# A change to a kernel

A Trainium2 kernel in raw Bass for eight cores. Each change is traced through the code before it is run; then its result is given, and at the end why.

## The inputs

From the reference program:

~~~python
D_MODEL = 2048
BATCH = 1
SEQ = 8192
DEPTH = 1
MEM_LEN = 256
HEAD_DIM = 128
N_CONV_GROUPS = 4
CONV_W = N_CONV_GROUPS * HEAD_DIM
CONV_K = 31
N_FOX_HEADS = 8
FOX_W = N_FOX_HEADS * HEAD_DIM
N_MEM_HEADS = 4
MEM_W = N_MEM_HEADS * HEAD_DIM
MIX_W = CONV_W + FOX_W + MEM_W
Q_BLOCK = 128
EPS = 1e-6
FORGET_BIAS_INIT = 2.0
SPLITS = (
    CONV_W,
    2 * CONV_W,
    3 * CONV_W,
    3 * CONV_W + FOX_W,
    3 * CONV_W + 2 * FOX_W,
    3 * CONV_W + 3 * FOX_W,
    3 * CONV_W + 3 * FOX_W + N_FOX_HEADS,
    3 * CONV_W + 4 * FOX_W + N_FOX_HEADS,
    3 * CONV_W + 4 * FOX_W + N_FOX_HEADS + MEM_W,
)
D_IN = 3 * CONV_W + 4 * FOX_W + N_FOX_HEADS + 2 * MEM_W
def setup_inputs(seed: int = 0) -> dict:
    key = jax.random.key(seed)
    ks = jax.random.split(key, 16)
    n = jax.random.normal
    f32 = jnp.float32
    return {
        "x": n(ks[0], (BATCH, SEQ, D_MODEL), f32),
        "mem": n(ks[1], (BATCH, MEM_LEN, D_MODEL), f32),
        "norm_g": 1.0 + 0.05 * n(ks[2], (DEPTH, D_MODEL), f32),
        "mem_norm_g": 1.0 + 0.05 * n(ks[3], (DEPTH, D_MODEL), f32),
        "w_in": n(ks[4], (DEPTH, D_MODEL, D_IN), f32) * D_MODEL ** -0.5,
        "b_f": FORGET_BIAS_INIT + 0.1 * n(ks[5], (DEPTH, N_FOX_HEADS), f32),
        "conv_w": n(ks[6], (DEPTH, CONV_K, CONV_W), f32) * CONV_K ** -0.5,
        "conv_b": 0.02 * n(ks[7], (DEPTH, CONV_W), f32),
        "conv_ln_g": 1.0 + 0.05 * n(ks[8], (DEPTH, CONV_W), f32),
        "conv_ln_b": 0.02 * n(ks[9], (DEPTH, CONV_W), f32),
        "w_conv_pw": n(ks[10], (DEPTH, CONV_W, CONV_W), f32) * CONV_W ** -0.5,
        "w_mem_kv": n(ks[11], (DEPTH, D_MODEL, 2 * MEM_W), f32) * D_MODEL ** -0.5,
        "w_out": n(ks[12], (DEPTH, MIX_W, D_MODEL), f32) * MIX_W ** -0.5,
        "final_g": 1.0 + 0.05 * n(ks[13], (D_MODEL,), f32),
    }
~~~

## The kernel

This version passes the check below. Parts that the changes do not touch are left out, as marked.

~~~python
from contextlib import ExitStack
import numpy as np
import ml_dtypes
import concourse.bass as bass
import concourse.mybir as mybir
from concourse.bass_utils import run_bass_kernel_spmd
F32 = mybir.dt.float32
BF16 = mybir.dt.bfloat16
AF = mybir.ActivationFunctionType
ALU = mybir.AluOpType
AX = mybir.AxisListType
NCORES = 8
S = 8192
D = 2048
NJ = 8
H = 8
DIN = 6664
EPS = 1e-6
SCALE = 128.0 ** -0.5
C_A, C_B, C_G = 0, 512, 1024
C_Q, C_K, C_V, C_F, C_FG, C_MQ, C_MG = 1536, 2560, 3584, 4608, 4616, 5640, 6152
NEG = -1.0e30
NCH = 16
LAG = 3
NPB = 6
GW = 256
WGROUPS = [("b", 0), ("a", 0), ("b", 1), ("a", 1), ("mq", 0), ("mk", 0), ("mq", 1), ("mk", 1), ("fg", 0), ("mv", 0), ("fg", 1), ("mv", 1),
           ("fg", 2), ("fg", 3), ("mg", 0), ("mg", 1), ("q", 0), ("q", 1), ("q", 2), ("q", 3), ("g", 0), ("g", 1)]
MOVING = ("fg", "mg", "mv")
VG = ((0, 384), (384, 384), (768, 264))
BASE = 16640
A_CONST = BASE
A_Q = BASE + 5120
A_WK = A_Q + 16384
A_WV = A_WK + 32768
A_X0 = A_WV + 33024
A_X1 = A_X0 + 16384
A_KT = A_X1 + 16384
A_V = A_KT + 16384
A_O = A_V + 16512
A_P = A_O + 33024
A_GT = A_P + 4096
A_YB = A_GT + 2048
A_XP = A_YB + 2048
A_SM = A_XP + 12288
A_END = 229344
class Order:
    def __init__(self, sem):
        self.sem = sem
        self.n = 0
    def inc(self, inst):
        inst.then_inc(self.sem, 1)
        self.n += 1
        return self.n
def pieces_of(c):
    g = c // 2
    live = NJ - g
    if live <= 4:
        return [(g, live)]
    a = (live + 1) // 2
    return [(g, a), (g + a, live - a)]
def ticks_of(c):
    return [(h, p, kt) for h in range(H) for p in range(len(pieces_of(c))) for kt in range(4)]
def slots_of(n):
# ... lines 65 to 71 left out
    if n == NCH:
        for j in range(NJ):
            for ncg in range(4):
                proj += [(2 * 512, ("W", j, ncg, part)) for part in range(8)]
# ... lines 76 to 82 left out
    for cost, slot in proj:
# ... lines 84 to 88 left out
        if slot[0] == "W":
            _, j, ncg, part = slot
            if (j, ncg, part) == (4, 3, 7):
                out.append(("YR", NJ - 1))
            if j == 5 and part in (3, 7):
                out.append(("YD", NJ - 1, 2 * ncg + part // 7))
            if (j, ncg, part) == (6, 1, 3):
                out.append(("Y", NJ - 1))
            if j >= 1 and (ncg, part) == (0, 5):
                out.append(("FN", j - 1))
# ... lines 99 to 123 left out
    if n == NCH:
        out.append(("FN", NJ - 1))
    return out
SLOTS = [slots_of(n) for n in range(NCH + 1)]
TICKS = [ticks_of(c) for c in range(NCH)]
TB = [sum(len(TICKS[i]) for i in range(c)) for c in range(NCH + 1)]
AB = [TB[c] // 4 for c in range(NCH + 1)]
GI = {}
# ... lines 132 to 139 left out
def ybank(g):
    return (GI[("V", 2 * g + 3, 3, 0)] if g < NJ - 1 else GI[("W", 6, 1)]) + 1
def diag_no(c, u):
    return 32 * c + sum(1 for t in TICKS[c][:u] if t[1] == 0)
def wide_no(c, u):
    n = sum(32 for i in range(c) if pieces_of(i)[0][1] > 1)
    return n + (sum(1 for t in TICKS[c][:u] if t[1] == 0) if pieces_of(c)[0][1] > 1 else 0)
def build_nc():
    nc = bass.Bass("TRN2", target_bir_lowering=False)
    def din(name, shape, dt=F32):
        return nc.dram_tensor(name, list(shape), dt, kind="ExternalInput").ap()
    x_all = din("x_all", [S, D])
    xT_d = din("x_t", [NCH, 128, 16, 512])
    x_own = din("x_own", [NJ * 128, D])
    x_halo = din("x_halo", [256, D])
    mem = din("mem", [256, D])
# ... lines 156 to 171 left out
    out = nc.dram_tensor("out", [NJ * 128, D], F32, kind="ExternalOutput").ap()
    gscr = nc.dram_tensor("gscr", [NJ, 128, 1024], BF16, kind="Internal").ap()
    ycscr = nc.dram_tensor("ycscr", [128, 4, 1024], BF16, kind="Internal").ap()
    ymscr = nc.dram_tensor("ymscr", [128, 4, 1024], BF16, kind="Internal").ap()
    es = ExitStack()
    with es:
        def sem(name):
            return es.enter_context(nc.semaphore(name))
        def at(name, shape, dt, off):
            size = int(np.prod(shape[1:])) * (4 if dt == F32 else 2)
            assert off % 32 == 0 and BASE <= off and off + size <= A_END, (name, off, size)
            return nc.alloc_sbuf_tensor_at(name, list(shape), dt, offset=off)
        def ps(scope, name, shape, dt):
            return scope.enter_context(nc.psum_tensor(name, list(shape), dt))
        def wrows(src, a, b, c0, ncols):
            return src[a * 128:b * 128, c0:c0 + ncols].rearrange("(k p) c -> p k c", p=128)
# ... lines 188 to 202 left out
        V = [at(f"V_{i}", [128, 4, H, 129], BF16, A_V + 8256 * i) for i in range(2)]
# ... lines 204 to 212 left out
        def square(e, q):
            t, half, it = q // 2, q % 2, 16 + q if q < 8 else 32 + q
            e.wait_ge(d_xp[it % 3], 16 * (it // 3 + 1))
            e.activation(out=xp[it % 3][:], in_=xp[it % 3][:], func=AF.Square,
                         accum_out=ssq[:, t // 4 % 2, 2 * (t % 4) + half:2 * (t % 4) + half + 1]).then_inc(s_xsq, 1)
        d_xT = [sem("d_xT0"), sem("d_xT1")]
        def rstd_of(e, c):
            e.wait_ge(s_ss, c + 1)
            e.activation(out=lnv[:], in_=ssum[:], func=AF.Ln, bias=cst[:, 0:1], scale=1.0 / D).then_inc(s_rl, 1)
            e.wait_ge(s_rl, c + 1)
            e.activation(out=rstd4[:, c, :], in_=lnv[:], func=AF.Exp, scale=-0.5).then_inc(s_rstd, 1)
        def sum_of(e, c):
            e.wait_ge(s_xsq, 8 * c + 8)
            s_ = ssq[:, c % 2, :].rearrange("p (i two) -> p i two", two=2)
            e.tensor_tensor(out=ssum[:], in0=s_[:, :, 0], in1=s_[:, :, 1], op=ALU.add).then_inc(s_ss, 1)
        p2 = ExitStack()
        with p2:
# ... lines 230 to 232 left out
            hb = [at(f"hb_{i}", [128, D], BF16, A_X1 + 4096 * i) for i in range(4)]
            acc = at("acc_1", [128, 4, 1024], F32, A_X1)
            ycT = at("ycT_1", [128, 4, 1024], BF16, A_X1)
            hTo = at("hTo_1", [128, 16, 1024], BF16, A_O)
            wb = [at(f"wb_{i}", [128, 16, GW], BF16, (A_KT, A_KT + 8192, A_Q, A_Q + 8192, A_X0, A_X0 + 8192)[i]) for i in range(6)]
            hTh = at("hTh_1", [128, 16, 256], BF16, A_V)
            gfs = [at(f"gfs_{i}", [128, NJ, GW], BF16, A_V + 4096 * i) for i in range(2)]
            ymem = at("ymem_1", [128, NJ, 512], BF16, A_V)
            mean = at("mean_1", [128, 1024], F32, A_WK + 28672)
            rstd = at("rstd_1", [128, 1024], F32, A_WK + 16384)
            hmT = at("hmT_1", [128, 16, 256], BF16, A_V + 8256)
            gmem = at("gmem_1", [128, NJ, 512], BF16, A_V + 8256)
            u2T = at("u2T_1", [128, 4, 1024], BF16, A_V + 8256)
            uext = at("uext_1", [128, 4, NJ, 160], F32, A_WK)
            mqT = at("mqT_1", [128, 4, 1024], BF16, A_WK + 20480)
            ymT = at("ymT_1", [128, 4, 1024], BF16, A_WK + 20480)
# ... lines 249 to 271 left out
            s_omm, s_oevA, s_oevV = sem("s_omm"), sem("s_oevA"), sem("s_oevV")
            s_cv, s_lsq, s_ls, s_lv, s_lrt = sem("s_cv"), sem("s_lsq"), sem("s_ls"), sem("s_lv"), sem("s_lrt")
            s_u2, s_mvone = sem("s_u2"), sem("s_mvone")
            s_ms, s_mex, s_mpv, s_mrec, s_ym = sem("s_ms"), sem("s_mex"), sem("s_mpv"), sem("s_mrec"), sem("s_ym")
            NTL = 12
            def tile_src(t):
                if t < 8:
                    return x_own[t * 128:(t + 1) * 128, :]
                if t < 10:
                    return x_halo[(t - 8) * 128:(t - 7) * 128, :]
                return mem[(t - 10) * 128:(t - 9) * 128, :]
            def tile_dst(t, half):
                k = slice(half * 8, half * 8 + 8)
                if t < 8:
                    return hTo[:, k, t * 128:(t + 1) * 128]
                if t < 10:
                    return hTh[:, k, (t - 8) * 128:(t - 7) * 128]
                return hmT[:, k, (t - 10) * 128:(t - 9) * 128]
            def tr_evac(t, half):
                return (s_trA if t % 2 == 0 else s_trV), (t // 2) * 2 + half + 1
            groups = WGROUPS
            accs = []
            oslots = []
            def put(kind, wi, t, qc):
                oslots.append(("A", len(accs)))
                accs.append((kind, wi, groups[wi][1] if wi is not None else 0, t, qc))
            def put_group(wi):
                kind = groups[wi][0]
                if kind in ("fg", "mg"):
                    for j in range(NJ):
                        put(kind, wi, j, 0)
                elif kind in ("mk", "mv"):
                    for t in range(2):
                        put(kind, wi, t, 0)
                else:
                    for ct in range(2):
                        for qc in range(3 if kind in "ab" else 2):
                            put(kind, wi, ct, qc)
            oslots += [("N", 0), ("N", 1), ("T", 0), ("N", 2), ("N", 3), ("T", 1), ("T", 2), ("T", 3), ("N", 4), ("N", 5)]
            put("b", 0, 0, 0)
            oslots += [("T", 4), ("N", 6)]
            put("b", 0, 1, 0)
            oslots += [("T", 5), ("N", 7)]
            put("a", 1, 0, 0)
            oslots += [("T", 6)]
            put("a", 1, 1, 0)
            oslots += [("T", 7), ("N", 8)]
            put("b", 0, 0, 1)
            oslots += [("N", 9)]
            put("b", 0, 1, 1)
            put("a", 1, 0, 1)
            oslots += [("T", 8)]
            put("a", 1, 1, 1)
            oslots += [("T", 9)]
            put("b", 2, 0, 0)
            put("b", 2, 0, 1)
            for t in range(2):
                put("b", 0, t, 2)
            for t in range(2):
                put("a", 1, t, 2)
            oslots.append(("FV", 0))
            put("b", 2, 1, 0)
            oslots += [("CV", 0, 6), ("FV", 1), ("N", 10)]
            put("b", 2, 1, 1)
            oslots += [("FV", 2), ("N", 11)]
            put("b", 2, 0, 2)
            put("b", 2, 1, 2)
            oslots += [("T", 10), ("T", 11)]
            fv, fs = 3, 0
            for t in range(2):
                for qc in range(3):
                    put("a", 3, t, qc)
                    if (t, qc) in ((0, 1), (1, 0), (1, 1)):
                        oslots.append(("FV", fv))
                        fv += 1
            for wi in range(4, 16):
                kind = groups[wi][0]
                n0 = len(oslots)
                put_group(wi)
                behind = {"mq": (1, 3), "fg": (2, 5), "mg": (2, 5)}.get(kind, ())
                if wi == 13:
                    behind = (1, 3, 5, 7)
                tail = oslots[n0:]
                del oslots[n0:]
                for n, slot in enumerate(tail):
                    oslots.append(slot)
                    if n in behind:
                        if fv < 16:
                            oslots.append(("FV", fv))
                            fv += 1
                        else:
                            oslots.append(("S0", fs))
                            fs += 1
            assert (fv, fs) == (16, 8), (fv, fs)
            oslots.append(("MS", 0))
            fk = 0
            for r in range(16):
                put("q", 16 + r // 4, r // 2 % 2, r % 2)
                oslots.append(("MP", r))
                if r % 2 == 1 and r < 15:
                    oslots.append(("MS", r // 2 + 1))
                if r == 4:
                    oslots.append(("LS",))
                if r in (5, 7):
                    for qc in range(2):
                        put("lm" if r == 5 else "lq", None, 0, qc)
                if r in (9, 11):
                    oslots.append(("SR", (r - 9) // 2))
                if r == 8:
                    oslots.append(("RS",))
                if r >= 12:
                    oslots.append(("U", r - 12))
                if r >= 10:
                    oslots.append(("FK", fk))
                    fk += 1
            for j in range(NJ):
                put("ymt", None, j, 0)
            for i in range(8):
                put("g", 20 + i // 4, i // 2 % 2, i % 2)
                oslots.append(("FK", fk))
                fk += 1
                if i < 4:
                    oslots.append(("US", i))
            for i in range(8):
                put("pw", None, i // 2, i % 2)
                if i in (3, 7):
                    oslots.append(("FK", fk))
                    fk += 1
            assert fk == 16
            wbuf = [wi % 6 if wi < 18 else wi % 2 for wi in range(len(groups))]
            wold = [max([v for v in range(wi) if wbuf[v] == wbuf[wi]], default=None) for wi in range(len(groups))]
            wfill = [sum(wbuf[v] == wbuf[wi] for v in range(wi + 1)) for wi in range(len(groups))]
            NACC = len(accs)
            last_of = [max(n for n, a in enumerate(accs) if a[1] == wi) + 1 for wi in range(len(groups))]
            ev_of = []
            nA = nV = 0
            for a in accs:
                if a[0] in ("a", "lm", "lq", "pw"):
                    nV += 1
                    ev_of.append((s_oevV, nV))
                else:
                    nA += 1
                    ev_of.append((s_oevA, nA))
            def nacc(kind):
                return max(n for n, a in enumerate(accs) if a[0] == kind) + 1
            def nev(kind):
                return ev_of[nacc(kind) - 1]
            def udst(ct, qc):
                return uext[:, ct, 4 * qc:4 * qc + 4, 32:160] if qc < 2 else uext[:, ct, :, 0:32]
            def usrc(pm_, qc):
                return pm_[:, 0:512].rearrange("p (j t) -> p j t", t=128) if qc < 2 else pm_[:, 0:256].rearrange("p (j t) -> p j t", t=32)
            KROW = [0, 1, 2, 3, 4, 5, 6, 7, 8, 9, 14, 15, 10, 11, 12, 13]
            def item_done(it):
                if it < 16:
                    return s_fdA, it + 1
                if it < 24:
                    return s_xsq, it - 16 + 1
                if it < 40:
                    return s_fdA, it - 24 + 17
                return s_xsq, it - 32 + 1
            def item_of(q):
                return 16 + q if q < 8 else 32 + q
            def ring_load(e, it, src):
                if it >= 3:
                    e.wait_ge(*item_done(it - 3))
                e.dma_start(out=xp[it % 3][:], in_=src).then_inc(d_xp[it % 3], 16)
            def x_piece(q):
                return x_all[q // 2 * 128:(q // 2 + 1) * 128, q % 2 * 1024:(q % 2 + 1) * 1024]
            def p2_sync(e):
                for t in range(NTL):
                    if t >= 4:
                        e.wait_ge(s_h, t - 3)
                    if t == 0:
                        e.dma_start(out=ident[:], in_=ident_d).then_inc(d_ident, 16)
# ... lines 446 to 465 left out
            def p2_gpsimd(e):
                def load_half(wi, h):
                    e.dma_start(out=wb[wbuf[wi]][:, 8 * h:8 * h + 8, :], in_=w_pack[wi, :, 8 * h:8 * h + 8, :]).then_inc(d_wb[wbuf[wi]][h], 16)
                def load(wi):
                    if wold[wi] is not None:
                        e.wait_ge(s_omm, last_of[wold[wi]])
                    for h in range(2):
                        load_half(wi, h)
                def load_x0(a):
                    e.dma_start(out=xT[0][:, a:a + 8, :], in_=xT_d[0, :, a:a + 8, :]).then_inc(d_xT[0], 16)
# ... lines 476 to 492 left out
            def p2_tensor(e):
                for slot in oslots:
# ... lines 495 to 532 left out
                    elif slot[0] == "A":
                        mi = slot[1]
                        kind, wi, gi, t, qc = accs[mi]
                        pm_ = pmo[mi % 4]
                        if wi is not None:
                            w_ = wb[wbuf[wi]]
                            w_t = w_[:].rearrange("p k c -> p (k c)").rearrange("p (t k c) -> p t k c", t=2, k=16)
                            d_w = d_wb[wbuf[wi]]
                            first_use = all(a[1] != wi for a in accs[:mi])
                            if kind in MOVING:
                                if first_use:
                                    e.wait_ge(d_w[0], 16 * wfill[wi])
                            elif all(a[1] != wi or a[3] != t for a in accs[:mi]):
                                e.wait_ge(d_w[t], 16 * wfill[wi])
                        if mi >= 4:
                            e.wait_ge(*ev_of[mi - 4])
                        if kind == "b" and qc < 2:
                            e.wait_ge(*tr_evac(4 * qc + 2, 1))
# ... lines 551 to 554 left out
                        if kind == "mk":
                            e.wait_ge(*tr_evac(10, 1))
                            e.wait_ge(*tr_evac(11, 1))
                        if kind == "ymt":
                            if t == 0:
                                e.wait_ge(s_ym, 32)
                            for hh in range(4):
                                inst = e.transpose(out=pm_[:].bitcast(BF16)[:, hh * 128:(hh + 1) * 128], in_=ymem[:, t, hh * 128:(hh + 1) * 128], identity=ident[:])
                        elif kind == "lm":
                            e.wait_ge(s_ls, 3)
                            inst = e.matmul(out=pm_[:], lhsT=ones_f[:], rhs=mean[:, qc * 512:(qc + 1) * 512], start=True, stop=True)
                        elif kind == "lq":
                            e.wait_ge(s_ls, 6)
                            inst = e.matmul(out=pm_[:], lhsT=ones_f[:], rhs=uflat[:, qc * 512:(qc + 1) * 512], start=True, stop=True)
                        elif kind == "pw":
# ... lines 570 to 575 left out
                        else:
                            for k in range(16):
                                if kind in MOVING and first_use and k == 8:
                                    e.wait_ge(d_w[1], 16 * wfill[wi])
                                if kind in ("fg", "mg"):
                                    inst = e.matmul(out=pm_[:, 0:GW], lhsT=hTo[:, k, t * 128:(t + 1) * 128], rhs=w_[:, k, :], start=(k == 0), stop=(k == 15))
                                elif kind == "mk":
# ... lines 583 to 591 left out
            def p2_scalar(e):
                e.wait_ge(s_cst, 3)
                for slot in oslots:
# ... lines 595 to 616 left out
                    elif slot[0] == "S0":
                        square(e, slot[1])
                    elif slot[0] == "FV":
                        k = slot[1]
                        if k in (0, 3, 7):
# ... lines 622 to 626 left out
                    elif slot[0] == "FK":
                        k = slot[1]
                        it = 24 + k
                        if k == 0:
                            e.wait_ge(s_omm, nacc("lq"))
                        if k == 8:
                            e.wait_ge(s_lv, 12)
# ... lines 634 to 638 left out
                    elif slot[0] == "LS":
                        e.wait_ge(s_cv, 124)
                        for ct in range(4):
                            e.activation(out=uflat[:, ct * 1024:(ct + 1) * 1024], in_=acc[:, ct, :], func=AF.Square).then_inc(s_lsq, 1)
                    elif slot[0] == "RS":
                        rstd_of(e, 0)
                    elif slot[0] == "SR":
                        qc = slot[1]
                        sl = slice(qc * 512, (qc + 1) * 512)
                        e.wait_ge(*ev_of[nacc("lq") - 2 + qc])
                        e.activation(out=rstd[:, sl], in_=rstd[:, sl], func=AF.Sqrt, bias=cst[:, 0:1], scale=1.0).then_inc(s_lrt, 1)
                    elif slot[0] == "US":
                        ct = slot[1]
                        if ct == 0:
                            e.wait_ge(s_ym, 32)
                            e.wait_ge(s_lv, 12)
                        e.activation(out=u2T[:, ct, :], in_=acc[:, ct, :], func=AF.Silu, bias=convp[:, 2, ct:ct + 1],
                                     scale=convp[:, 1, ct:ct + 1]).then_inc(s_u2, 1)
                    elif slot[0] == "A":
                        mi = slot[1]
                        kind, wi, gi, t, qc = accs[mi]
                        pm_ = pmo[mi % 4]
                        if kind == "lm":
                            continue
                        if kind in ("a", "lq", "pw"):
                            continue
                        e.wait_ge(s_omm, mi + 1)
                        if kind == "b":
                            inst = e.activation(out=udst(gi * 2 + t, qc), in_=usrc(pm_, qc), func=AF.Sigmoid)
                        elif kind == "g":
                            inst = e.activation(out=gconv[:, gi * 2 + t, qc * 512:(qc + 1) * 512], in_=pm_[:], func=AF.Silu)
                        elif kind == "q":
                            inst = e.activation(out=qT[:, gi * 2 + t, qc * 512:(qc + 1) * 512], in_=pm_[:], func=AF.Copy, scale=SCALE)
                        elif kind == "mq":
                            inst = e.activation(out=mqT[:, gi * 2 + t, qc * 512:(qc + 1) * 512], in_=pm_[:], func=AF.Copy, scale=SCALE)
                        elif kind == "mk":
                            inst = e.copy(out=mkT[:, gi * 2 + t, :], in_=pm_[:, 0:256])
                        elif kind == "mv":
                            e.wait_ge(s_mvone, 1)
                            inst = e.copy(out=mv[:, t, 2 * gi:2 * gi + 2, 0:128], in_=pm_[:, 0:256].rearrange("p (h d) -> p h d", d=128))
                        elif kind == "fg":
                            if gi >= 2 and t == 0:
                                e.wait_ge(d_gsp[gi % 2], 16)
                            inst = e.activation(out=gfs[gi % 2][:, t, :], in_=pm_[:, 0:GW], func=AF.Silu)
                        elif kind == "mg":
                            inst = e.activation(out=gmem[:, t, gi * GW:(gi + 1) * GW], in_=pm_[:, 0:GW], func=AF.Silu)
                        else:
                            inst = e.copy(out=ymT[:, :, t * 128:(t + 1) * 128], in_=pm_[:].bitcast(BF16)[:, 0:512].rearrange("p (h t) -> p h t", t=128))
                        inst.then_inc(s_oevA, 1)
                        if kind == "fg" and t == NJ - 1:
                            e.wait_ge(*ev_of[mi])
                            e.dma_start(out=gscr[:, :, gi * GW:(gi + 1) * GW].rearrange("j p c -> p j c"), in_=gfs[gi % 2][:]).then_inc(d_gsp[gi % 2], 16)
                        if kind == "ymt" and t == NJ - 1:
                            e.wait_ge(*ev_of[mi])
                            e.dma_start(out=ymscr, in_=ymT[:]).then_inc(d_yms, 16)
                e.wait_ge(s_oevV, nV)
                e.dma_start(out=ycscr, in_=ycT[:]).then_inc(d_ycs, 16)
            def p2_vector(e):
# ... lines 697 to 699 left out
                e.memset(mv[:], 1.0).then_inc(s_mvone, 1)
                e.wait_ge(d_grep, 16)
                cv, lv = Order(s_cv), Order(s_lv)
                def conv(n0, n1):
                    for n in range(n0, n1):
                        ct, k = n // 31, n % 31
                        a_ct = acc[:, ct, :].rearrange("p (j t) -> p j t", t=128)
                        if k == 0:
                            cv.inc(e.tensor_scalar(out=a_ct, in0=uext[:, ct, :, 2:130], scalar1=convw[:, ct, 0:1],
                                                   scalar2=convp[:, 0, ct:ct + 1], op0=ALU.mult, op1=ALU.add))
                        else:
                            e.wait_ge(s_cv, n)
                            cv.inc(e.scalar_tensor_tensor(out=a_ct, in0=uext[:, ct, :, 2 + k:130 + k], scalar=convw[:, ct, k:k + 1],
                                                          in1=a_ct, op0=ALU.mult, op1=ALU.add))
                for slot in oslots:
                    if slot[0] == "N":
                        t = slot[1]
                        x_, s_, h_ = xb[t % 4], ss[t], hb[t % 4]
                        e.wait_ge(s_rt, t + 1)
                        e.reciprocal(out=s_[:, 2:3], in_=s_[:, 1:2]).then_inc(s_rcp, 1)
                        e.wait_ge(s_rcp, t + 1)
                        if t == 10:
                            e.wait_ge(d_mg, 16)
                        e.scalar_tensor_tensor(out=h_[:], in0=x_[:], scalar=s_[:, 2:3], in1=(g_rep if t < 10 else mg_rep)[:],
                                               op0=ALU.mult, op1=ALU.mult).then_inc(s_h, 1)
                        if t == NTL - 1:
                            e.wait_ge(d_wfst, 16)
                            e.wait_ge(d_gcol, 16)
                            e.wait_ge(s_h, NTL)
                            e.tensor_tensor(out=wv[:, :, 1024:1032], in0=wfst[:], in1=g_col[:][:, :, None].to_broadcast([128, 16, 8]),
                                            op=ALU.mult).then_inc(s_wf, 1)
                    elif slot[0] == "T":
                        t = slot[1]
                        if t % 2 == 1:
                            for half in range(2):
                                e.wait_ge(s_tr, 2 * t + half + 1)
                                e.tensor_copy(out=tile_dst(t, half), in_=pTt[1][half][:]).then_inc(s_trV, 1)
                    elif slot[0] == "MP":
                        r = slot[1]
                        a, half = r // 2, r % 2
                        qc, hh = a // 4, a % 4
                        if r == 0:
                            for b in range(2):
                                e.wait_ge(d_gsp[b], 32)
                        e.wait_ge(s_mpv, r + 1)
                        e.reciprocal(out=rec[:, r % 2, :], in_=pam[r % 2][:, 0:258].rearrange("p (i d) -> p i d", d=129)[:, :, 128]).then_inc(s_mrec, 1)
                        e.wait_ge(s_mrec, r + 1)
                        for i in range(2):
                            j = 4 * qc + 2 * half + i
                            e.scalar_tensor_tensor(out=ymem[:, j, hh * 128:(hh + 1) * 128], in0=pam[r % 2][:, i * 129:i * 129 + 128],
                                                   scalar=rec[:, r % 2, i:i + 1], in1=gmem[:, j, hh * 128:(hh + 1) * 128],
                                                   op0=ALU.mult, op1=ALU.mult).then_inc(s_ym, 1)
                    elif slot[0] == "CV":
                        e.wait_ge(d_convw, 32)
                        e.wait_ge(*ev_of[max(m for m, a in enumerate(accs) if a[:2] == ("a", 1))])
                        conv(slot[1], slot[2])
                    elif slot[0] == "RS":
                        sum_of(e, 0)
                    elif slot[0] == "SR":
                        qc = slot[1]
                        sl = slice(qc * 512, (qc + 1) * 512)
                        e.wait_ge(s_lrt, qc + 1)
                        lv.inc(e.reciprocal(out=rstd[:, sl], in_=rstd[:, sl]))
                    elif slot[0] == "U":
                        ct = slot[1]
                        if ct == 0:
                            e.wait_ge(s_lv, 4)
                            e.wait_ge(s_lsq, 4)
                        n = lv.inc(e.tensor_tensor(out=acc[:, ct, :], in0=acc[:, ct, :], in1=mean[:], op=ALU.subtract))
                        e.wait_ge(s_lv, n)
                        lv.inc(e.tensor_tensor(out=acc[:, ct, :], in0=acc[:, ct, :], in1=rstd[:], op=ALU.mult))
                    elif slot[0] == "A":
                        mi = slot[1]
                        kind, wi, gi, t, qc = accs[mi]
                        pm_ = pmo[mi % 4]
                        sl = slice(qc * 512, (qc + 1) * 512)
                        if kind == "a":
                            b_mi = accs.index(("b", wi - 1, gi, t, qc))
                            e.wait_ge(*ev_of[b_mi])
                            if gi == 1:
                                n = 3 * t + qc
                                conv(6 if n == 0 else 10 + 2 * n, 12 + 2 * n)
                            e.wait_ge(s_omm, mi + 1)
                            d = udst(gi * 2 + t, qc)
                            e.tensor_tensor(out=d, in0=usrc(pm_, qc), in1=d, op=ALU.mult).then_inc(s_oevV, 1)
                            if mi + 1 == nacc("a"):
                                e.wait_ge(*ev_of[mi])
                                conv(22, 124)
                                for ct in range(1, 4):
                                    e.wait_ge(s_cv, 124)
                                    if ct > 1:
                                        e.wait_ge(s_ls, ct - 1)
                                    e.tensor_tensor(out=mean[:], in0=acc[:, 0, :] if ct == 1 else mean[:], in1=acc[:, ct, :], op=ALU.add).then_inc(s_ls, 1)
                        elif kind == "lm":
                            e.wait_ge(s_omm, mi + 1)
                            e.tensor_scalar_mul(out=mean[:, sl], in0=pm_[:], scalar1=1.0 / 512).then_inc(s_oevV, 1)
                            e.wait_ge(*ev_of[mi])
                            lv.inc(e.tensor_tensor(out=rstd[:, sl], in0=mean[:, sl], in1=mean[:, sl], op=ALU.mult))
                            if qc == 1:
                                for ct in range(1, 4):
                                    e.wait_ge(s_lsq, ct + 1)
                                    if ct > 1:
                                        e.wait_ge(s_ls, 2 + ct)
                                    e.tensor_tensor(out=uflat[:, 0:1024], in0=uflat[:, 0:1024], in1=uflat[:, ct * 1024:(ct + 1) * 1024],
                                                    op=ALU.add).then_inc(s_ls, 1)
                        elif kind == "lq":
                            e.wait_ge(s_lv, qc + 1)
                            e.wait_ge(s_omm, mi + 1)
                            e.scalar_tensor_tensor(out=rstd[:, sl], in0=pm_[:], scalar=1.0 / 512, in1=rstd[:, sl],
                                                   op0=ALU.mult, op1=ALU.subtract).then_inc(s_oevV, 1)
                        elif kind == "pw":
                            e.wait_ge(s_omm, mi + 1)
                            e.tensor_tensor(out=ycT[:, t, sl], in0=pm_[:], in1=gconv[:, t, sl], op=ALU.mult).then_inc(s_oevV, 1)
        p4 = ExitStack()
        with p4:
            KT = [at(f"KT_{i}", [128, H, 512], BF16, A_KT + 8192 * i) for i in range(2)]
            O = at("O_1", [128, NJ, H, 129], F32, A_O)
            P = [at(f"P_{i}", [128, 512], BF16, A_P + 1024 * i if i < 4 else A_SM + 2112 + 1024 * (i - 4)) for i in range(NPB)]
            gt = at("gt_1", [128, H, 128], BF16, A_GT)
            yb = at("yb_1", [128, H, 128], BF16, A_YB)
            zc = at("zc_1", [128, 4, H], F32, A_SM + 384)
            lce = at("lce_1", [128, 4, H], F32, A_SM + 512)
            lc = at("lc_1", [128, 4, H], F32, A_SM + 640)
            zs = at("zs_1", [128, 2, 4, H], F32, A_SM + 768)
            suf = at("suf_1", [128, 4, H], F32, A_SM + 1024)
            tmpx = at("tmpx_1", [128, H, 4], F32, A_SM + 1152)
            rest = at("rest_1", [128, H], F32, A_SM + 1280)
            fin = at("fin_1", [128, 2, H], F32, A_SM + 1312)
            fac = [at(f"fac_{i}", [128, 2, H], F32, A_SM + 1376 + 64 * i) for i in range(2)]
            bnd = [at(f"bnd_{i}", [128, 4, H], F32, A_SM + 1504 + 128 * i) for i in range(2)]
            bdg = [at(f"bdg_{i}", [128, 4, H], F32, A_SM + 1760 + 128 * i) for i in range(2)]
            yrec = at("yrec_1", [128, H], F32, A_SM + 2016)
            wo7 = at("wo7_1", [128, D], BF16, A_XP)
            xo = [at("xo_0", [128, D], F32, A_XP + 4096), at("xo_1", [128, D], F32, A_X1), at("xo_2", [128, D], F32, A_X1 + 8192)]
            yc5 = at("yc5_1", [128, 4, 1024], BF16, A_X0)
            ym5 = at("ym5_1", [128, 4, 1024], BF16, A_X0 + 8192)
            obuf = [at(f"obuf_{i}", [128, D], F32, A_WK + 8192 * i) for i in range(2)]
            fg_rep = at("fgrep_1", [128, D], F32, A_WK + 16384)
            sso = [at(f"sso_{i}", [128, 8], F32, A_SM + 2048 + 32 * i) for i in range(2)]
            wov = wv[:].rearrange("p k c -> p (k c)")[:, 0:16384].rearrange("p (k c) -> p k c", c=D)
            def wo(mt):
                if mt < 7:
                    return O[:, mt, :, :].rearrange("p h d -> p (h d)").bitcast(BF16)[:, 0:D]
                return wo7[:] if mt == 7 else wov[:, mt - 8, :]
            def ysrc(mt, j):
                if mt < 4:
                    return yc5[:, mt, j * 128:(j + 1) * 128]
                if mt < 12:
                    return qT[:, mt - 4, j * 128:(j + 1) * 128]
                return ym5[:, mt - 12, j * 128:(j + 1) * 128]
# ... lines 850 to 861 left out
            def oslot(w, s):
                if w == 4:
                    return (0, 0) if s == 0 else (1, 129 * (s - 1))
                return 0, 129 * s
            def p4_sync(e):
# ... lines 867 to 875 left out
                def load_xo(j):
                    e.dma_start(out=xo[j % 3][:], in_=x_own[j * 128:(j + 1) * 128, :]).then_inc(d_xo[j % 3], 16)
# ... lines 878 to 885 left out
                e.dma_start(out=fg_rep[:], in_=fg_rep_d).then_inc(d_fg, 16)
                for j in range(NJ):
                    for half in range(2):
                        sl = slice(half * 1024, (half + 1) * 1024)
                        e.wait_ge(s_fn, 2 * j + half + 1)
                        e.dma_start(out=out[j * 128:(j + 1) * 128, sl], in_=obuf[j % 2][:, sl]).then_inc(d_out[j % 2], 16)
                    if j + 3 < NJ:
                        load_xo(j + 3)
                for b in range(2):
                    e.wait_ge(d_out[b], 32 * (NJ // 2))
            def p4_gpsimd(e):
                e.wait_ge(s_omm, nacc("ymt"))
                e.memset(V[0][:], 1.0).then_inc(s_init, 1)
                e.wait_ge(s_omm, NACC)
# ... lines 900 to 908 left out
                def load_wo(mt, sm):
                    e.dma_start(out=wo(mt), in_=w_out[mt * 128:(mt + 1) * 128, :]).then_inc(sm, 16)
# ... lines 911 to 920 left out
            def p4_tensor(e):
                for n in range(NCH + 1):
                    x_, c = xT[n % 2], n - 1
                    for slot in SLOTS[n]:
# ... lines 925 to 991 left out
                        elif slot[0] == "W":
                            _, j, ncg, part = slot
                            gi = GI[("W", j, ncg)]
                            if part == 0:
# ... lines 996 to 1000 left out
                                if (j, ncg) == (6, 2):
                                    e.wait_ge(s_yev, NJ)
                            if (j, ncg, part) == (0, 0, 4):
                                e.wait_ge(d_wov, 16 * 8)
# ... lines 1005 to 1070 left out
            def p4_vector(e):
                zv = Order(s_zv)
                for n in range(NCH + 1):
                    c = n - 1
                    for slot in SLOTS[n]:
                        if slot[0] == "V" and slot[3] == 7:
# ... lines 1077 to 1087 left out
                            if cg == 2:
                                e.scalar_tensor_tensor(out=zc[:, i, :], in0=pm[gi % 2][:, 256:264], scalar=r_, in1=bf_rep[:],
                                                       op0=ALU.mult, op1=ALU.add).then_inc(s_z, 1)
                            nh = min(w, 384 if cg < 2 else 256) // 128
                            e.tensor_scalar_mul(out=V[n % 2][:, i, 3 * cg:3 * cg + nh, 0:128],
# ... lines 1093 to 1098 left out
                        elif slot[0] == "Z":
# ... lines 1100 to 1105 left out
                            zv.inc(e.tensor_tensor(out=tmpx[:], in0=tot.rearrange("p i h -> p h i"),
                                                   in1=nsel[:, n % 2:n % 2 + 1, :].to_broadcast([128, H, 4]), op=ALU.mult))
                            k = zv.inc(e.tensor_tensor(out=suf[:, 2, :], in0=tot[:, 2, :], in1=tot[:, 3, :], op=ALU.add))
                            e.wait_ge(s_zv, k)
                            zv.inc(e.reduce_sum(out=rest[:], in_=tmpx[:], axis=AX.X))
                            k = zv.inc(e.tensor_tensor(out=suf[:, 1, :], in0=tot[:, 1, :], in1=suf[:, 2, :], op=ALU.add))
                            e.wait_ge(s_zv, k)
                            k = zv.inc(e.tensor_tensor(out=suf[:, 0, :], in0=tot[:, 0, :], in1=suf[:, 1, :], op=ALU.add))
                            e.wait_ge(s_zv, k)
                            k = zv.inc(e.tensor_tensor(out=bnd[n % 2][:], in0=cum, in1=suf[:], op=ALU.subtract))
# ... lines 1116 to 1119 left out
                            e.wait_ge(s_zv, k)
                            k = zv.inc(e.tensor_tensor(out=bdg[n % 2][:], in0=bnd[n % 2][:], in1=rest[:, None, :].to_broadcast([128, 4, H]), op=ALU.add))
                            e.wait_ge(s_zv, k)
                            e.tensor_tensor(out=bdg[n % 2][:], in0=bdg[n % 2][:],
                                            in1=negm[:, n % 2, :][:, :, None].to_broadcast([128, 4, H]), op=ALU.add).then_inc(s_bias, 1)
                        elif slot[0] == "RS":
                            sum_of(e, slot[1])
                        elif slot[0] == "T":
                            u = slot[1]
                            if 0 <= u - LAG - 1 < len(TICKS[c]) and TICKS[c][u - LAG - 1][2] == 3:
# ... lines 1130 to 1136 left out
                                if p == 0 or w == 4:
                                    o_ = O[:, j0, h, :]
                                    f_ = fac[c % 2][:, 1 if p == 0 else 0, h:h + 1]
                                    inst = e.scalar_tensor_tensor(out=o_, in0=o_, scalar=f_, in1=po[:, 0, 0:129], op0=ALU.mult, op1=ALU.add)
                                    lo = 1
                                else:
                                    lo = 0
                                if w > lo:
                                    o_ = O[:, j0 + lo:j0 + w, h, :]
                                    bk, c0 = oslot(w, lo)
                                    i_ = po[:, bk, c0:c0 + 129 * (w - lo)].rearrange("p (j d) -> p j d", d=129)
                                    inst = e.scalar_tensor_tensor(out=o_, in0=o_, scalar=fac[c % 2][:, 0, h:h + 1], in1=i_, op0=ALU.mult, op1=ALU.add)
                                inst.then_inc(s_rs, 1)
                            if 0 <= u - 1 < len(TICKS[c]) and TICKS[c][u - 1][1] == 0:
# ... lines 1151 to 1159 left out
                        elif slot[0] == "W" and slot[3] == 7:
# ... lines 1161 to 1165 left out
                            e.wait_ge(s_mm, gi + 1)
                            e.tensor_tensor(out=xo[j % 3][:, sl], in0=pm[gi % 2][:], in1=xo[j % 3][:, sl], op=ALU.add).then_inc(s_ev, 1)
                        elif slot[0] == "FN":
                            j = slot[1]
# ... lines 1170 to 1205 left out
def prep_inputs(inputs, c):
    f32 = np.float32
    x = np.asarray(inputs["x"], f32)[0]
    tiles = [c + 8 * j for j in range(NJ)]
    x_own = np.concatenate([x[t * 128:(t + 1) * 128] for t in tiles], axis=0)
    x_halo = np.zeros((256, D), f32)
# ... lines 1212 to 1220 left out
    k = np.arange(128)
    uinc = (k[:, None] <= k[None, :]).astype(f32)
    m = np.arange(8)
    val = 128 * (m[None, :, None] - c) + k[:, None, None] - k[None, None, :]
    dmask = (val <= 0).astype(f32).astype(ml_dtypes.bfloat16)
    row = lambda v: np.ascontiguousarray(np.broadcast_to(v.astype(f32).reshape(1, 2, 4), (128, 2, 4)))
    w_in, w_mkv = np.asarray(inputs["w_in"], f32)[0], np.asarray(inputs["w_mem_kv"], f32)[0]
    first = {"mq": (w_in, C_MQ), "b": (w_in, C_B), "a": (w_in, C_A), "mk": (w_mkv, 0), "mv": (w_mkv, 512), "mg": (w_in, C_MG),
             "fg": (w_in, C_FG), "q": (w_in, C_Q), "g": (w_in, C_G)}
    w_pack = np.zeros((len(WGROUPS), 128, 16, GW), f32)
    for wi, (kind, i) in enumerate(WGROUPS):
        w_ = first[kind][0][:, first[kind][1] + i * GW:first[kind][1] + (i + 1) * GW]
        if kind in MOVING:
# ... lines 1234 to 1248 left out
def kernel(**inputs):
    nc = build_nc()
    in_maps = [prep_inputs(inputs, c) for c in range(NCORES)]
    res = run_bass_kernel_spmd(nc, in_maps, core_ids=list(range(NCORES)))
    outp = np.zeros((1, S, D), np.float32)
    for c in range(NCORES):
        o = np.asarray(res.results[c]["out"], np.float32)
        for j in range(NJ):
            t = c + 8 * j
            outp[0, t * 128:(t + 1) * 128] = o[j * 128:(j + 1) * 128]
    return outp
~~~

## The check

Each version is built for the chip and then run in the instruction-level simulator with its race detector on. The run must end, and the outputs must be finite and agree with the reference within bounds. A version can fail by a data race, a semaphore race, a deadlock, NaN or inf, wrong values, a read of memory that it has not written, or a refusal by the build. The simulator fills memory that was never written with NaN and refuses most reads of bytes that still belong to an earlier tile.

## Change 1, to the kernel above

~~~diff
--- before.py
+++ after.py
@@ -329,28 +329,26 @@
                 put("b", 0, t, 2)
             for t in range(2):
                 put("a", 1, t, 2)
-            oslots.append(("FV", 0))
             put("b", 2, 1, 0)
-            oslots += [("CV", 0, 6), ("FV", 1), ("N", 10)]
+            oslots += [("CV", 0, 6)]
             put("b", 2, 1, 1)
-            oslots += [("FV", 2), ("N", 11)]
             put("b", 2, 0, 2)
             put("b", 2, 1, 2)
-            oslots += [("T", 10), ("T", 11)]
-            fv, fs = 3, 0
+            fv, fs = 0, 0
             for t in range(2):
                 for qc in range(3):
                     put("a", 3, t, qc)
-                    if (t, qc) in ((0, 1), (1, 0), (1, 1)):
+                    if t == 0 and qc < 2:
+                        oslots.append(("N", 10 + qc))
+                    if t == 1:
                         oslots.append(("FV", fv))
                         fv += 1
+            oslots += [("T", 10), ("T", 11), ("CV", 22, 124)]
             for wi in range(4, 16):
                 kind = groups[wi][0]
                 n0 = len(oslots)
                 put_group(wi)
-                behind = {"mq": (1, 3), "fg": (2, 5), "mg": (2, 5)}.get(kind, ())
-                if wi == 13:
-                    behind = (1, 3, 5, 7)
+                behind = {"mq": (0, 1, 2, 3), "fg": (1, 4, 7) if wi == 8 else (2, 5), "mg": (2, 5)}.get(kind, ())
                 tail = oslots[n0:]
                 del oslots[n0:]
                 for n, slot in enumerate(tail):
@@ -384,9 +382,10 @@
                 if r >= 10:
                     oslots.append(("FK", fk))
                     fk += 1
-            for j in range(NJ):
-                put("ymt", None, j, 0)
             for i in range(8):
+                if i == 1:
+                    for j in range(NJ):
+                        put("ymt", None, j, 0)
                 put("g", 20 + i // 4, i // 2 % 2, i % 2)
                 oslots.append(("FK", fk))
                 fk += 1
@@ -752,7 +751,15 @@
                     elif slot[0] == "CV":
                         e.wait_ge(d_convw, 32)
                         e.wait_ge(*ev_of[max(m for m, a in enumerate(accs) if a[:2] == ("a", 1))])
+                        if slot[2] == 124:
+                            e.wait_ge(*ev_of[nacc("a") - 1])
                         conv(slot[1], slot[2])
+                        if slot[2] == 124:
+                            for ct in range(1, 4):
+                                e.wait_ge(s_cv, 124)
+                                if ct > 1:
+                                    e.wait_ge(s_ls, ct - 1)
+                                e.tensor_tensor(out=mean[:], in0=acc[:, 0, :] if ct == 1 else mean[:], in1=acc[:, ct, :], op=ALU.add).then_inc(s_ls, 1)
                     elif slot[0] == "RS":
                         sum_of(e, 0)
                     elif slot[0] == "SR":
@@ -782,14 +789,6 @@
                             e.wait_ge(s_omm, mi + 1)
                             d = udst(gi * 2 + t, qc)
                             e.tensor_tensor(out=d, in0=usrc(pm_, qc), in1=d, op=ALU.mult).then_inc(s_oevV, 1)
-                            if mi + 1 == nacc("a"):
-                                e.wait_ge(*ev_of[mi])
-                                conv(22, 124)
-                                for ct in range(1, 4):
-                                    e.wait_ge(s_cv, 124)
-                                    if ct > 1:
-                                        e.wait_ge(s_ls, ct - 1)
-                                    e.tensor_tensor(out=mean[:], in0=acc[:, 0, :] if ct == 1 else mean[:], in1=acc[:, ct, :], op=ALU.add).then_inc(s_ls, 1)
                         elif kind == "lm":
                             e.wait_ge(s_omm, mi + 1)
                             e.tensor_scalar_mul(out=mean[:, sl], in0=pm_[:], scalar1=1.0 / 512).then_inc(s_oevV, 1)
~~~

### Trace

1. Hunks, in order.
 - H1a: FV 0..2, N10, N11, T10, T11 move. N10 and N11 now follow a3(0,0) and a3(0,1), FV 0..2 follow a3(1,*), then T10, T11 and a new `("CV", 22, 124)`. Touches hb[2], hb[3], hmT, wv, xp, acc, uext, mean.
 - H1b: new `behind` positions for the FV and S0 slots.
 - H2: the eight ymt accumulators move from before g0 to between g0 and g1. Touches pmo banks, ymem, ymT, gconv, s_omm and s_oevA numbers.
 - H3/H4: conv(22,124) and the three mean sums move from the last "a" evacuation to the CV slot. Touches s_cv, s_ls, s_oevV.

2. Do the FV and S0 counts still meet the assert? The a3 loop gives 3 at t==1. The mq groups wi 4 and 6 have four accumulators each, all in `behind`, so fv is 3+4+4=11. fg at wi 8 gives (1,4,7), so 14. fg at wi 10 gives (2,5), so 16. wi 12, 13, 14 and 15 give two S0 each, so fs=8. `assert (fv, fs) == (16, 8)` closes it. In H2, FK is 6 from r=10..15, 8 from g, 2 from pw, 16 in all.

3. Is every conv step issued once, in order? CV(0,6) gives n=0..5. a3 n=0 gives conv(6,12), n=1 conv(12,14), n=2 conv(14,16), n=5 conv(20,22). The new slot gives 22..123. Each step with k>0 does `e.wait_ge(s_cv, n)`, and s_cv ends at 124, as scalar's LS needs. Before 22, vector waits `ev_of[nacc("a") - 1]`; only "a" has incremented s_oevV by then, all from vector, so the value covers all 12 writes to uext, each of which waited for its "b" sigmoid. The sums wait s_cv 124 and then s_ls 1 and 2; s_ls reaches 3 for lm as before. The DRAIN does not make same-engine read-after-write safe (the Trainium skill's VectorE page), and these waits supply what is required.

4. Can acc overwrite hb before T10 and T11 have read it? acc is at A_X1 with 4096 bytes per ct, so hb[2] is acc ct2 and hb[3] is acc ct3. N10 and N11 now run among the a3 convs, but those reach only n=21, which is ct0 (n//31). acc ct0 over hb[0] begins at CV(0,6), after vector's T9 waited s_tr 20, which covers T8 too. ct1 starts at n=31 and ct2 at n=62, both in CV(22,124). Just before that slot vector executes T11: `e.wait_ge(s_tr, 2 * t + half + 1)` with values 23 and 24. TensorE matmuls complete in program order, by the skill's TensorE page, so 24 also covers T10's reads. Closed by that wait.

5. Can N10 overwrite hb[2] while T6 still reads it? Vector has passed T7, s_tr 16, and T9, s_tr 20, before N10. Closed likewise for hb[3].

6. Do mk and mv still find hmT written? mk waits `tr_evac(10,1)` on scalar and `tr_evac(11,1)` on vector. Both T slots precede wi 5 on every engine, and vector's copy precedes the long conv. gmem and u2T reuse hmT's bytes only later. The gfs tiles reuse hTh only after fg's s_omm, past all a3 qc=2 matmuls on TensorE.

7. Is there a cycle through the rearranged FV? The waits at `if k in (0, 3, 7)` are left out. In the passing order FV0 stood before scalar's N10, and N10's vector part needs s_rt 11 from scalar; so FV0 cannot need s_h above 10, and N8/N9 are still ahead of CV(0,6). FV1 and FV2 have no such wait. FV3 now follows scalar's T10 evacuation, as it did before the change. So FV 0..2 do not wait for vector's N10 or N11, and a sync queue blocked on `item_done` still advances.
 Tensor side: b2(1,2) waits ev_of[mi-4], which is a1(1,2), done before CV. a3(0,0) waits b2(1,0) from scalar. mq0(0,0) waits a3(0,2), evacuated before T11 and CV on vector. T11 waits for N11, which waits a3(0,1)'s slot. No cycle. During the long conv, mq, mk, mv, fg and mg are all evacuated on scalar.

8. Does wv take harm? N11 writes wv columns 1024:1032 after `e.wait_ge(s_h, NTL)`, now before FV0 rather than after FV2. FV's body and the address of xb are left out. Scalar keeps k order, and any s_h wait is met no earlier than before. Nothing printed opens a hazard.

9. S0 and FK: items 16..23 run after all 16 FV; `item_done` numbers follow execution order, since s_fdA counts FV then FK and s_xsq counts S0. xp reuse is waited through it. RS at r=8 needs s_xsq 8, already issued.

10. ymt after g0. The numbers from `nacc`, `ev_of` and `last_of` are recomputed from accs, and scalar visits the same order. First trip: g0 into pmo[m%4], then ymt t=0 waits s_ym 32; 16 MP slots give 2 each, 32. Middle, t=3: it waits ev_of[mi-4], which is g0. Last, t=7: scalar waits its own evacuation and starts the ymscr DMA, now before FK7. g1 waits for the ymt t=4 evacuation.
 Does US0, now before ymt on scalar, block it? It waits s_ym 32 and s_lv 12. lm gives 2, SR 2, U 8, and all of those vector slots precede g0. No dependence on ymt.

11. ymT covers A_WK+20480..28672, over mqT and later wk rows 10..13. mqT readers are earlier MS matmuls on TensorE, complete before the transposes. KROW puts rows 10..13 at k=12..15, that is from g i=6 on, after the DMA issue at i=1; the wait there is among the left-out lines. FK6 after g0 is row 6, in uext/uflat, already guarded by `nacc("lq")` at k=0. No new overlap with ymT.

12. gconv is now written by g0 before ymt. Its address is left out. TensorE readers of any earlier tile there finish in program order before g0's s_omm. A vector reader in MP 15 would not be covered by g0's wait; MP reads pam, rec and gmem, and gmem is at A_V+8256, shared with u2T. rec's address is left out, so a small doubt remains.

13. p4_gpsimd waits `nacc("ymt")` and then memsets V[0], A_V..A_V+8256. ymem lies inside and is read only by ymt; u2T starts exactly at A_V+8256, so pw and US do not collide. The hTh and gfs readers ended before ymem was written, by the d_gsp 32 waits. Starting this memset before g1 finishes is harmless on the printed addresses.

14. Weighing: no fault found on the printed lines. The riskiest new access is conv(22,124) writing acc ct2 and ct3 over hb[2] and hb[3]; vector's s_tr 24 wait at T11 closes it. Residual doubt lies in left-out addresses (gconv, xb) and in the hidden FK and FV waits. The forecast is a pass.

Verdict before the run: it passes the check (chance of passing: 84 in 100).

### Result

The version passed the check. It also gave the right result on a Trainium2 chip.

## Why change 1 passed

A near version failed with a data race:

~~~text
RaceCondition: Single-core race (core 0)
WRITE(acc_1_76) without proper synchronization with prior op READ(hb_2_74) which is PE instruction #545, but this WRITE is only synchronized with PE instructions through #544.
Prior Instruction I-1338 :  PE Matmult out=[dt.bfloat16@pT_0_set:[[1024, 128], [1, 128]]] in=[dt.bfloat16@ident_1_43_set:[[128, 128], [1, 128]], dt.bfloat16@hb_2_74_set:[[2048, 128], [1, 128]]] start_tensor_calc=True stop_tensor_calc=True is_transpose=True tile_size=(128, 128) tile_position=(0, 0) 
[cut]
~~~

From that version to this one:

~~~diff
--- before.py
+++ after.py
@@ -344,5 +344,5 @@
                         oslots.append(("FV", fv))
                         fv += 1
-            oslots += [("T", 10), ("T", 11)]
+            oslots += [("T", 10), ("T", 11), ("CV", 22, 124)]
             for wi in range(4, 16):
                 kind = groups[wi][0]
@@ -752,5 +752,13 @@
                         e.wait_ge(d_convw, 32)
                         e.wait_ge(*ev_of[max(m for m, a in enumerate(accs) if a[:2] == ("a", 1))])
+                        if slot[2] == 124:
+                            e.wait_ge(*ev_of[nacc("a") - 1])
                         conv(slot[1], slot[2])
+                        if slot[2] == 124:
+                            for ct in range(1, 4):
+                                e.wait_ge(s_cv, 124)
+                                if ct > 1:
+                                    e.wait_ge(s_ls, ct - 1)
+                                e.tensor_tensor(out=mean[:], in0=acc[:, 0, :] if ct == 1 else mean[:], in1=acc[:, ct, :], op=ALU.add).then_inc(s_ls, 1)
                     elif slot[0] == "RS":
                         sum_of(e, 0)
@@ -782,12 +790,4 @@
                             d = udst(gi * 2 + t, qc)
                             e.tensor_tensor(out=d, in0=usrc(pm_, qc), in1=d, op=ALU.mult).then_inc(s_oevV, 1)
-                            if mi + 1 == nacc("a"):
-                                e.wait_ge(*ev_of[mi])
-                                conv(22, 124)
-                                for ct in range(1, 4):
-                                    e.wait_ge(s_cv, 124)
-                                    if ct > 1:
-                                        e.wait_ge(s_ls, ct - 1)
-                                    e.tensor_tensor(out=mean[:], in0=acc[:, 0, :] if ct == 1 else mean[:], in1=acc[:, ct, :], op=ALU.add).then_inc(s_ls, 1)
                         elif kind == "lm":
                             e.wait_ge(s_omm, mi + 1)
~~~

The easiest place to break is the memory shared by `acc` and `hb`. Both start at `A_X1`, and each `ct` block of `acc` (1024 float32) is 4096 bytes, the stride of `hb`, so `acc` ct2 lies exactly on `hb[2]` and ct3 on `hb[3]`. `conv` enters ct2 at n=62, inside `conv(22, 124)`. TensorE's transposes for T10 and T11 read `hb[2]` and `hb[3]`.

The near version ran that conv in the last "a" evacuation, ahead of the T10 and T11 slots. There vector's newest TensorE wait is `e.wait_ge(s_omm, mi + 1)`, which fits "only synchronized with PE instructions through #544". Instruction #545 is a transpose reading `hb_2`. In slot order T10 is the first TensorE reader of `hb[2]` after that accumulator, so #545 is T10's first.

This version places `("CV", 22, 124)` after `("T", 11)`. Vector first waits `e.wait_ge(s_tr, 2 * t + half + 1)` with 23 and 24. The skill's TensorE page says matmuls complete in program order, so 24 also covers T10. The deciding rule comes from code and message: an overwrite needs a wait that covers the other engine's last read. The added `e.wait_ge(*ev_of[nacc("a") - 1])` keeps `uext` ready for the conv.

The trace in hindsight. The forecast was right. Step 4 decided it: it set `acc` ct2 and ct3 on `hb[2]` and `hb[3]`, and closed the overwrite with s_tr 23 and 24, the wait whose absence the near version's message shows. The recounts hold: 16 FV, 8 S0, 16 FK, conv 0 to 123, the mi-4 partners in steps 7 and 10, and 12 "a" evacuations.

Step 7's words on FV1 and FV2 rest on left-out lines, as do step 11's reading of wk rows from `KROW` and step 12's doubt about `gconv` and `rec`. The clean run with the race detector settles those doubts for the simulated schedule, and the chip gave the right result.

To carry over. When a long overwrite is moved among slots, list the tiles that alias its output and find, on the writing engine and before the first overlapping step, the wait that covers the other engine's last read of each.
